# A change to a kernel

A Trainium2 kernel in raw Bass for eight cores. Each change is traced through the code before it is run; then its result is given, and at the end why.

## The inputs

From the reference program:

~~~python
D_MODEL = 2048
BATCH = 4
SEQ = 2048
DEPTH = 1
DEC_BATCH = 128
DEC_SEQ = 8
PAST_LEN = 8192
D_CONV = D_MODEL // 2
CONV_WIDTH = 3
HEAD_DIM = 64
N_HEADS = (D_MODEL // 2) // HEAD_DIM
N_KV_HEADS = N_HEADS // 4
GROUP = N_HEADS // N_KV_HEADS
D_ATTN = N_HEADS * HEAD_DIM
D_KV = N_KV_HEADS * HEAD_DIM
WINDOW = 128
NUM_BUCKETS = 32
MAX_DISTANCE = 128
D_FF = -(-8 * D_MODEL // (3 * 256)) * 256
EPS = 1e-6
SPLIT_SIZES = (D_CONV, D_CONV, D_CONV, D_ATTN, D_KV, D_KV, D_MODEL, D_MODEL)
D_IN_PROJ = 3 * D_CONV + D_ATTN + 2 * D_KV + 2 * D_MODEL
def setup_inputs(seed: int = 0) -> dict:
    key = jax.random.key(seed)
    ks = jax.random.split(key, 20)
    f32 = jnp.float32
    wc = min(WINDOW, PAST_LEN)
    def nrm(k, shape, scale):
        return jax.random.normal(k, shape, f32) * scale
    return {
        'x_prompt': nrm(ks[0], (BATCH, SEQ, D_MODEL), 1.0),
        'x_sample': nrm(ks[1], (DEC_BATCH, DEC_SEQ, D_MODEL), 1.0),
        'cache_k': nrm(ks[2], (DEPTH, DEC_BATCH, wc, N_KV_HEADS, HEAD_DIM), 1.0),
        'cache_v': nrm(ks[3], (DEPTH, DEC_BATCH, wc, N_KV_HEADS, HEAD_DIM), 1.0),
        'state_conv': nrm(ks[4], (DEPTH, DEC_BATCH, CONV_WIDTH - 1, D_CONV), 1.0),
        'rel_bias': nrm(ks[5], (NUM_BUCKETS, N_HEADS), 0.5),
        'w_in': nrm(ks[6], (DEPTH, D_MODEL, D_IN_PROJ), D_MODEL ** -0.5),
        'w_conv': nrm(ks[7], (DEPTH, CONV_WIDTH, D_CONV), CONV_WIDTH ** -0.5),
        'w_conv_out': nrm(ks[8], (DEPTH, D_CONV, D_MODEL), D_CONV ** -0.5),
        'sinks': nrm(ks[9], (DEPTH, N_HEADS), 0.5),
        'w_attn_out': nrm(ks[10], (DEPTH, D_ATTN, D_MODEL), D_ATTN ** -0.5),
        'w_o': nrm(ks[11], (DEPTH, D_MODEL, D_MODEL), D_MODEL ** -0.5),
        'g_mix': 1.0 + nrm(ks[12], (DEPTH, D_MODEL), 0.02),
        'g_ffn': 1.0 + nrm(ks[13], (DEPTH, D_MODEL), 0.02),
        'w_gate': nrm(ks[14], (DEPTH, D_MODEL, D_FF), D_MODEL ** -0.5),
        'w_up': nrm(ks[15], (DEPTH, D_MODEL, D_FF), D_MODEL ** -0.5),
        'w_down': nrm(ks[16], (DEPTH, D_FF, D_MODEL), D_FF ** -0.5),
        'g_final': 1.0 + nrm(ks[17], (D_MODEL,), 0.02),
    }
~~~

## The kernel

This version passes the check below. Parts that the changes do not touch are left out, as marked.

~~~python
import math
from contextlib import ExitStack
import numpy as np
import concourse.bass as bass
import concourse.mybir as mybir
from concourse.bass_utils import run_bass_kernel_spmd
F32 = mybir.dt.float32
BF16 = mybir.dt.bfloat16
AF = mybir.ActivationFunctionType
ALU = mybir.AluOpType
AX = mybir.AxisListType
D = 2048
DFF = 5632
DIN = 8704
NCORES = 8
# ... lines 16 to 18 left out
EXT = TR + 128
NSEQ = 16
EPS = 1e-6
NEG = -30000.0
KC = D // 128
NW = 6
# ... lines 25 to 41 left out
def build():
    nc = bass.Bass("TRN2", target_bir_lowering=False)
    def din(name, shape):
        return nc.dram_tensor(name, list(shape), F32, kind="ExternalInput").ap()
    def dout(name, shape):
        return nc.dram_tensor(name, list(shape), F32, kind="ExternalOutput").ap()
    x_ext = din("x_ext", [EXT, D])
# ... lines 49 to 51 left out
    w_in = din("w_in", [D, DIN])
# ... lines 53 to 59 left out
    g_mix = din("g_mix", [1, D])
    g_ffn = din("g_ffn", [1, D])
    g_fin = din("g_fin", [1, D])
    rel_ext = din("rel_ext", [33, 16])
# ... lines 64 to 67 left out
    ident_d = din("ident", [128, 128])
# ... lines 69 to 78 left out
    with stack:
        arena = stack.enter_context(nc.sbuf_tensor("arena", [128, SB_BYTES // 2], BF16))
        psum = stack.enter_context(nc.psum_tensor("psum", [128, 8, 512], F32))
        def sem(name):
            return stack.enter_context(nc.semaphore(name))
        def at(off, shape, dt):
            n = 4 if dt == F32 else 2
            for s in shape:
                n *= s
            assert off % 64 == 0 and off + n <= SB_BYTES, (off, shape)
            ap = arena[:, off // 2:(off + n) // 2]
            if dt == F32:
                ap = ap.bitcast(F32)
            if len(shape) == 2:
                ap = ap.rearrange("p (a b) -> p a b", a=shape[0])
            elif len(shape) == 3:
                ap = ap.rearrange("p (a b c) -> p a b c", a=shape[0], b=shape[1])
            return ap
        def bank(b):
            return psum[:, b, :]
        def bank16(b):
            return psum[:, b, :].bitcast(BF16)
        def bcast_rows(ap2d, n):
            return bass.AP(ap2d.tensor, ap2d.offset, [[0, n]] + [list(x) for x in ap2d.ap[1:]])
        g_bc = at(0, [D], F32)
        ident_f = at(8192, [128], F32)
        ident_b = at(8704, [128], BF16)
        sink_bc = at(8960, [16], F32)
        hsel = at(9024, [16], F32)
        hmask = at(9088, [1], F32)
        wcv = at(9152, [3, 8], F32)
        stat = at(9280, [64], F32)
        sink_col = at(9536, [1], F32)
        tmp16 = at(9600, [16], F32)
        bias_s = at(9664, [136], F32)
        rel = at(10240, [16], F32)
        tt = at(10304, [383], F32)
        tr = at(11840, [383], F32)
        W0 = 13824
        wslots = [at(W0 + i * 8192, [4096], BF16) for i in range(NW)]
        R0 = 63488
        def KB(x):
            return R0 + int(x * 1024)
        xnT = at(KB(0), [KC, EXT], BF16)
        qT = at(KB(40), [8, TR], BF16)
        aT = at(KB(58), [8, TR], BF16)
        kz = at(KB(76), [2, 2, EXT], BF16)
# ... lines 126 to 141 stand in the diff
        uo_p = at(L2 + 4800, [8, 2], F32)
        chal = at(L2 + 4864, [2], F32)
        uo_s = at(L2 + 4928, [8, 32], F32)
        scT = at(L2 + 5952, [8, 32], F32)
        csb = [at(L2 + 6976 + i * 2048, [512], F32) for i in range(2)]
        t1b = [at(L2 + 11072 + i * 2048, [512], F32) for i in range(2)]
        t2b = at(L2 + 15168, [512], F32)
        sct = at(KB(137), [1024], F32)
        cst_p = at(KB(137), [1024], F32)
        cst_s = at(KB(141), [1024], F32)
        kvo = [at(i * 2048, [512], F32) for i in range(2)]
        pn = at(4096, [NSEQ, 128], BF16)
        attnT = qT
        sbs = [at(KB(137) + i * 2048, [512], F32) for i in range(3)]
        pts = at(KB(143), [2, 2, 2 * 128], BF16).rearrange("p b u (k t) -> p b u k t", k=2)
        pbs = [at(10304 + i * 1024, [2, 256], BF16) for i in range(2)]
        pq = [at(12352 + i * 256, [128], BF16) for i in range(2)]
        hm_b = at(12864, [128], BF16)
        ptq = at(13120, [256], BF16)
        NVB = 10
        ckb = [at(W0 + q // 4 * 8192 + 6144 + q % 4 * 512, [256], BF16) for q in range(NSEQ)]
        vsb = [at(W0 + (4 + i // 2) * 8192 + 6144 + i % 2 * 1024, [2, 2, 128], BF16) for i in range(4)]
        vsb += [at(KB(96) + i * 1024, [2, 2, 128], BF16) for i in range(6)]
        kts = [at(KB(102) + i * 512, [2, 128], BF16) for i in range(2)]
        sbq = at(KB(103), [136], F32)
        mergedT = at(KB(76), [KC, TR], BF16)
        sg = [at(KB(112) + i * 2048, [512], F32) for i in range(4)]
        mm = [at(KB(120) + i * 2048, [512], F32) for i in range(4)]
        h_acc = at(KB(0), [9, D], F32)
        hnT = at(KB(76), [KC, TR], BF16)
        hn_b = [at(KB(112) + i * 4096, [D], BF16) for i in range(2)]
        hjunk = at(KB(120), [D], BF16)
        guT = [at(KB(112) + i * 9216, [4, TR], BF16) for i in range(2)]
        NSG = 4
        sgl = [at(KB(130) + i * 2048, [512], F32) for i in range(NSG)]
        yjunk = at(KB(138), [512], BF16)
# ... lines 178 to 184 stand in the diff
        loads += [(1, p_cb, (n // 2 + 1) * 3) for n in range(16)]
        loads += [(1 + n % 3 // 2, p_mg, (n // 3 + 1) * 24) for n in range(24)]
        loads += [(1, p_wo, (n // 2 + 1) * 9) for n in range(8)]
        PHASES = [("gu", 0)]
        for j in range(NJ - 2):
# ... lines 190 to 192 left out
        for kind, j in PHASES:
            if kind == "gu":
                W_GU[j] = len(loads)
                loads += [(1, p_gu, (j * 2 + n // 2 + 1) * 12) for n in range(4)]
            else:
                W_DN[j] = len(loads)
                loads += [(1, p_dn, j * 36 + (n + 1) * 18) for n in range(2)]
        landed = []
# ... lines 201 to 212 stand in the diff
        st_cst, st_kvo, st_win = sem("st_cst"), sem("st_kvo"), sem("st_win")
        p_l, v_t, v_m, a_e, v_r, v_n, p_t, a_p, p_o, a_o = (sem("at_" + n) for n in ("l", "t", "m", "e", "r", "n", "pt", "p", "po", "o"))
        ld_k, ld_v = sem("ld_k"), [sem(f"ld_v{i}") for i in range(NVB)]
        sp_b, sv_k, sv_t, sv_m, sv_p, sv_o, sa_e, sv_r, sv_n = (sem("sm_" + n) for n in ("b", "k", "t", "m", "p", "o", "e", "r", "n"))
        a_mg, v_mg = sem("a_mg"), sem("v_mg")
        h_in, v_wo = [sem(f"h_in{i}") for i in range(9)], sem("v_wo")
        c_g2, c_g3 = sem("c_g2"), sem("c_g3")
        m_sq, m_rs, m_xb, m_tp, m_ev0, m_ev1 = (sem("m_" + n) for n in ("sq", "rs", "xb", "tp", "ev0", "ev1"))
        a_gu, v_gu, v_dn = sem("a_gu"), sem("v_gu"), sem("v_dn")
        v_nr, v_mr, v_fr = sem("v_nr"), sem("v_mr"), sem("v_fr")
        f_sq, f_rs, f_y, st_y = sem("f_sq"), sem("f_rs"), sem("f_y"), [sem(f"st_y{i}") for i in range(4)]
        v_ns = sem("v_ns")
        NT2 = 36 * (NJ - 2)
        bank_read = []
        for kind, j in PHASES[:-2]:
            for n in range(12 if kind == "gu" else 36):
                if kind == "gu":
                    bank_read += [(a_gu, 12 * j + n + 1), (v_gu, 12 * j + n + 1)]
                else:
                    bank_read.append((v_dn, 36 * j + n + 1))
# ... lines 233 to 238 stand in the diff
            for x in (1, 2):
                main_read += [(a_cc, 3 * c + x + 1), (v_u, 3 * c + x + 1), (v_a, 3 * c + x + 1)]
        def cv_bank(c, r):
            return bank((24 + 7 * c + r) % 3)
        NQS, NCS = 35, 104
# ... lines 244 to 252 left out
        for kind, j in PHASES[:-1]:
            if kind == "gu":
                gate_bank += [(n + 2 * i) % 8 for i in range(12)]
                n += 24
            else:
                down_bank += [(n + i) % 8 for i in range(36)]
                n += 36
# ... lines 260 to 282 stand in the diff
            e.dma_start(out=vnp_out, in_=kvo[0][:, 256:512]).then_inc(st_kvo, 16)
            e.wait_ge(a_kvo, 2)
            for s in range(NSEQ):
                e.dma_start(out=ks_out[s, 120:128, :], in_=kvo[1][s * 8:(s + 1) * 8, 0:256]).then_inc(st_kvo, 16)
                e.dma_start(out=vs_out[s, 120:128, :], in_=kvo[1][s * 8:(s + 1) * 8, 256:512]).then_inc(st_kvo, 16)
# ... lines 288 to 294 left out
            for i in range(9):
                e.dma_start(out=h_acc[:, i, :], in_=x_ext[128 + i * 128:128 + (i + 1) * 128, :]).then_inc(h_in[i], 16)
            e.wait_ge(st_kvo, 16 * 34)
            e.dma_start(out=g_bc, in_=bcast_rows(g_ffn, 128)).then_inc(c_g2, 16)
            e.wait_ge(m_xb, 9)
            e.dma_start(out=g_bc, in_=bcast_rows(g_fin, 128)).then_inc(c_g3, 16)
# ... lines 301 to 314 left out
        def _(e):
            def slot(n):
                if n >= NW:
                    _, used, count = loads[n - NW]
                    e.wait_ge(used, count)
                return wslots[n % NW], w_in_sem[n % NW]
            def load(n, src, r0, nk, c0, ncols):
                t, s = slot(n)
                e.dma_start(out=t[:, 0:nk * ncols].rearrange("p (k n) -> p k n", k=nk),
                            in_=src[r0:r0 + nk * 128, c0:c0 + ncols].rearrange("(k p) n -> p k n", p=128)).then_inc(s, 16)
            def conv_load(c):
                for kh in range(2):
                    load(W_CONV + 2 * c + kh, w_in, kh * 1024, 8, CV0 + c * 384, 384)
            def cache_keys(q):
                e.dma_start(out=ckb[q], in_=ck[q]).then_inc(ld_k, 16)
            def cache_values(q):
                if q >= NVB:
                    e.wait_ge(sp_b, q - NVB + 5)
# ... lines 333 to 346 stand in the diff
                e.memset(pbs[i].rearrange("p u k -> p (u k)"), 0.0).then_inc(g_z, 1)
                e.memset(pq[i], 0.0).then_inc(g_z, 1)
            conv_load(0)
            conv_load(1)
            for q in range(NSEQ):
                cache_keys(q)
            conv_load(2)
            for i in range(4):
                e.memset(vsb[i].rearrange("p i u c -> p (i u c)"), 0.0).then_inc(g_z, 1)
            e.wait_ge(g_z, 12)
# ... lines 357 to 361 left out
            for i in range(4, NVB):
                e.memset(vsb[i].rearrange("p i u c -> p (i u c)"), 0.0).then_inc(g_z, 1)
            e.wait_ge(g_z, 8 + NVB)
# ... lines 365 to 381 left out
            for nb in range(4):
                load(W_O + 2 * nb, w_o, 0, 8, nb * 512, 512)
                load(W_O + 2 * nb + 1, w_o, 1024, 8, nb * 512, 512)
            for kind, j in PHASES:
                if kind == "gu":
                    for hp in range(2):
                        load(W_GU[j] + 2 * hp, w_g, 0, KC, j * 512 + hp * 256, 256)
                        load(W_GU[j] + 2 * hp + 1, w_u, 0, KC, j * 512 + hp * 256, 256)
                else:
                    for nh in range(2):
                        load(W_DN[j] + nh, w_d, j * 512, 4, nh * 1024, 1024)
        @block.tensor
        def _(e):
            def wait_load(n):
                e.wait_ge(w_in_sem[n % NW], landed[n])
            def wk(n, nk):
                return wslots[n % NW].rearrange("p (k n) -> p k n", k=nk)
            def group(out, pairs):
                last = len(pairs) - 1
# ... lines 401 to 467 stand in the diff
                if pos >= 3:
                    read, count = main_read[pos - 3]
                    e.wait_ge(read, count)
                pos += 1
                return bank((pos - 1) % 3)
            def half(out, pairs, h):
                for k in range(8 * h, 8 * h + 8):
                    l, r = pairs[k]
                    ins = e.matmul(out, lhsT=l, rhs=r, start=(k == 0), stop=(k == 15))
                return ins
            def q_pairs(m, g):
                r0, n = G3[g]
                w3 = wk(W_Q + m // 2, KC)
                return [(w3[:, k, m % 2 * 128:(m % 2 + 1) * 128], xnT[:, k, 128 + r0:128 + r0 + n]) for k in range(KC)]
            def c_pairs(c, j, e0, n):
                w = [wslots[(W_CONV + 2 * c + kh) % NW][:, 0:8 * 384].rearrange("p (k n) -> p k n", k=8) for kh in range(2)]
                return [(w[k // 8][:, k % 8, j * 128:(j + 1) * 128], xnT[:, k, e0:e0 + n]) for k in range(KC)]
            def queries(m, i):
                if i == 0 and m % 2 == 0:
                    wait_load(W_Q + m // 2)
                if i in (0, 2, 4):
                    queries.bank = main_bank()
                if i == 4:
                    group(queries.bank[:, 0:128], q_pairs(m, 2)).then_inc(p_q, 1)
                else:
                    ins = half(queries.bank, q_pairs(m, i // 2), i % 2)
                    if i % 2 == 1:
                        ins.then_inc(p_q, 1)
            def conv(c, i):
                if i == 0:
                    wait_load(W_CONV + 2 * c)
                    wait_load(W_CONV + 2 * c + 1)
                    bk = main_bank()
                    group(bk[:, 384:386], c_pairs(c, 1, 126, 2))
                    group(bk[:, 386:388], c_pairs(c, 2, 126, 2))
                    group(bk[:, 0:128], c_pairs(c, 1, 1152, 128))
                    group(bk[:, 128:256], c_pairs(c, 2, 1152, 128))
                    group(bk[:, 256:384], c_pairs(c, 0, 1152, 128)).then_inc(p_cb, 1)
# ... lines 506 to 509 left out
                ins = half(conv.bank, c_pairs(c, (1, 2, 0)[r], 128 + g * 512, 512), h)
                if h == 1:
                    ins.then_inc((p_cc, p_ch, p_cb)[r], 1)
            def logits(s):
                m, blk, i = att_pair(s)
# ... lines 515 to 520 stand in the diff
                if s >= 2:
                    e.wait_ge(v_t, s - 1)
                bk = bank(3 + s % 2).rearrange("p (u k) -> p u k", u=2)
                ins = e.matmul(bk[:, :, 1:256], lhsT=qT[:, m, blk * 128:(blk + 1) * 128], rhs=kz[:, i, :, blk * 128 + 1:blk * 128 + 256],
                               start=True, stop=(blk > 0))
                if blk == 0:
                    for u in range(2):
                        ins = e.matmul(bk[:, u, 1:128], lhsT=ident_b, rhs=hm_b[:, 0:127], start=False, stop=(u == 1))
                ins.then_inc(p_l, 1)
            def turn(s):
# ... lines 531 to 533 left out
                elif s == 0:
                    e.wait_ge(a_kvo, 2)
                    e.wait_ge(v_v, 10)
                for u in range(2):
                    for kk in range(2):
                        c0 = (s % 2) * 512 + (u * 2 + kk) * 128
                        ins = e.transpose(out=bank16(5)[:, c0:c0 + 128], in_=pbs[s % 2][:, u, kk * 128:(kk + 1) * 128], identity=ident_b)
                ins.then_inc(p_t, 1)
            def output(q):
# ... lines 543 to 545 left out
                for b2 in range(2):
                    m, blk, i = att_pair(2 * q + b2)
                    c0 = (q % 2) * 256 + b2 * 128
                    for n, (u, kk) in enumerate(((0, 0), (0, 1), (1, 0), (1, 1))):
                        ins = e.matmul(bank(6)[:, c0:c0 + 128], lhsT=vz[:, blk + kk, i, u, :], rhs=pts[:, b2, u, kk, :],
                                       start=(n == 0), stop=(n == 3))
                ins.then_inc(p_o, 1)
            def sample(v):
                if v == 0:
                    e.wait_ge(v_z, 2)
                    e.wait_ge(a_q, 32)
                    e.wait_ge(g_z, 8 + NVB)
# ... lines 558 to 567 left out
                if 0 <= q:
                    e.wait_ge(ld_v[q % NVB], 32 * (q // NVB + 1))
                    for i in range(2):
                        for u in range(2):
                            o = bank(7)[:, 392 + i * 32:424 + i * 32]
                            e.matmul(o, lhsT=vsb[q % NVB][:, i, u, :], rhs=q_cv(ptq[:, 0:128])[:, 4 * i:4 * i + 4, u, :], start=(u == 0), stop=False)
                            ins = e.matmul(o, lhsT=vz[:, 9, i, u, :], rhs=q_cv(ptq[:, 128:256])[:, 4 * i:4 * i + 4, u, :], start=False, stop=(u == 1))
                q = v - 3
                if 0 <= q < NSEQ:
                    e.wait_ge(sv_n, 2 * q + 2)
                    e.transpose(out=bank16(7)[:, 256:384], in_=pq[q % 2], identity=ident_b)
                    ins = e.transpose(out=bank16(7)[:, 384:512], in_=pn[:, q, :], identity=ident_b)
                q = v - 1
                if 0 <= q < NSEQ:
                    for i in range(2):
                        ins = e.matmul(bank(7)[:, 257:384], lhsT=qbd[:, q, i, :], rhs=kts[q % 2][:, i, 1:128], start=(i == 0), stop=(i == 1))
                    for i in range(2):
                        for u in range(2):
                            ins = e.matmul(bank(7)[:, 384:392], lhsT=qbd[:, q, i, :], rhs=kz[:, i, u, 1152 + q * 8:1160 + q * 8],
                                           start=(i + u == 0), stop=(i + u == 2))
                q = v
                if q < NSEQ:
                    for i in range(2):
                        ins = e.transpose(out=bank16(7)[:, i * 128:(i + 1) * 128], in_=ckb[q][:, i * 128:(i + 1) * 128], identity=ident_b)
# ... lines 592 to 612 left out
            for c in range(8):
                ins = e.transpose(out=bank(3 + c // 4)[0:2, (c % 4) * 128:(c % 4 + 1) * 128], in_=uo_p[:, c, :], identity=ident_f)
            ins.then_inc(p_st, 1)
            for c in range(8):
                ins = e.transpose(out=bank(5 + c // 4)[0:32, (c % 4) * 128:(c % 4 + 1) * 128], in_=uo_s[:, c, :], identity=ident_f)
# ... lines 618 to 659 left out
            for i in range(9):
# ... lines 661 to 664 left out
                for c in range(KC):
                    o = bank16((i % 2) * 2 + c // 8)[:, (c % 8) * 128:(c % 8 + 1) * 128]
                    ins = e.transpose(out=o, in_=hn_b[i % 2][:, c * 128:(c + 1) * 128], identity=ident_b)
                ins.then_inc(m_tp, 1)
# ... lines 669 to 671 left out
            def next_bank():
                nonlocal pos
                if pos >= 8:
                    read, count = bank_read[pos - 8]
                    e.wait_ge(read, count)
                pos += 1
                return bank((pos - 1) % 8)
            def gate_up(j):
                for mi in range(4):
                    n = W_GU[j] + 2 * (mi // 2)
                    ms = slice(mi % 2 * 128, (mi % 2 + 1) * 128)
                    for gi, (r0, w) in enumerate(G3):
                        for u in range(2):
                            if mi % 2 == 0 and gi == 0:
                                wait_load(n + u)
                            bk = next_bank()
                            group(bk[:, 0:w], [(wk(n + u, KC)[:, k, ms], hnT[:, k, r0:r0 + w]) for k in range(KC)]).then_inc(p_gu, 1)
# ... lines 689 to 693 left out
            for kind, j in PHASES[:-2]:
                if kind == "gu":
                    gate_up(j)
                else:
                    e.wait_ge(v_gu, 12 * (j + 1))
                    for nb in range(4):
                        if nb % 2 == 0:
                            wait_load(W_DN[j] + nb // 2)
                        for i in range(9):
                            group(next_bank(), list(zip(rows(j, i), wd(j, nb)))).then_inc(p_dn, 1)
# ... lines 704 to 706 left out
            for i in range(9):
                if i % 4 == 0:
                    e.wait_ge(v_gu, 12 * NJ - 2 + i // 4)
                for nb in range(4):
                    group(next_bank(), list(zip(rows(NJ - 2, i) + rows(NJ - 1, i), wd(NJ - 2, nb) + wd(NJ - 1, nb)))).then_inc(p_dn, 1)
# ... lines 712 to 740 stand in the diff
                if g < 2:
                    e.activation(out=qT[:, m, g * 512:(g + 1) * 512], in_=bk, func=AF.Identity, scale=0.125).then_inc(a_q, 1)
                    return
                for u in range(2):
                    ps = slice(u * 64, (u + 1) * 64)
                    e.activation(out=qbd[ps, :, m // 4, m * 16 + u * 8:m * 16 + u * 8 + 8], in_=v3(bk[ps, 0:128]),
                                 func=AF.Identity, scale=0.125).then_inc(a_q, 1)
            def conv(c, i):
# ... lines 749 to 752 left out
                if i in (1, 3, 9):
                    if n >= 2:
                        e.wait_ge(v_u, n - 1)
                    if x == 0:
                        e.wait_ge(p_cb, n + 1)
                        e.activation(out=csb[n % 2][:, 0:128], in_=cv_bank(c, 0)[:, 0:128], func=AF.Identity).then_inc(a_cc, 1)
                    else:
                        e.wait_ge(p_cc, 2 * c + x)
                        e.activation(out=csb[n % 2], in_=cv_bank(c, 3 * x - 2), func=AF.Identity).then_inc(a_cc, 1)
                else:
# ... lines 763 to 765 left out
                    if x == 0:
                        e.activation(out=v3(t1b[n % 2][:, 0:128]), in_=us[:, :, 0:8], func=AF.Identity, scale=wcv[:, 0, c:c + 1]).then_inc(a_t1, 1)
                    else:
                        e.activation(out=t1b[n % 2], in_=ubuf[:, off:off + 512], func=AF.Identity, scale=wcv[:, 0, c:c + 1]).then_inc(a_t1, 1)
            def weights(s):
                st = 32 + s % 3 * 4
                for u in range(2):
# ... lines 773 to 775 left out
                    e.activation(out=sb, in_=sb, func=AF.Exp, bias=stat[:, st + u:st + u + 1],
                                 accum_out=stat[:, st + 2 + u:st + 3 + u]).then_inc(a_e, 1)
            def turned(q):
# ... lines 779 to 781 left out
                e.activation(out=pts.rearrange("p b u k t -> p (b u k t)"), in_=bank16(5), func=AF.Identity).then_inc(a_p, 1)
            def output(r):
                e.wait_ge(p_o, 2 * r + 2)
                m, b0 = r // 2, r % 2 * 512
                e.activation(out=attnT[:, m, b0:b0 + 512], in_=bank(6), func=AF.Identity).then_inc(a_o, 1)
# ... lines 787 to 820 left out
            def square2(i):
# ... lines 822 to 824 left out
                e.activation(out=hjunk, in_=h_acc[:, i, :], func=AF.Square, accum_out=stat[:, 16 + i:17 + i]).then_inc(m_sq, 1)
                e.wait_ge(m_sq, i + 1)
                e.activation(out=stat[:, 16 + i:17 + i], in_=stat[:, 16 + i:17 + i], func=AF.Sqrt, scale=1.0 / D, bias=EPS).then_inc(m_rs, 1)
            def evict2(i):
                e.wait_ge(m_tp, i + 1)
                e.activation(out=hnT[:, 0:8, i * 128:(i + 1) * 128], in_=bank16((i % 2) * 2).rearrange("p (c t) -> p c t", c=8),
                             func=AF.Identity).then_inc(m_ev0, 1)
# ... lines 832 to 844 left out
            def sums(i):
                for nb in range(4):
# ... lines 847 to 849 left out
                    e.activation(out=yjunk, in_=h_acc[:, i, nb * 512:(nb + 1) * 512], func=AF.Square,
                                 accum_out=ysum[:, i, nb:nb + 1]).then_inc(f_sq, 1)
            def root(i):
                e.wait_ge(v_ns, i + 1)
                e.activation(out=stat[:, 54 + i:55 + i], in_=stat[:, 54 + i:55 + i], func=AF.Sqrt, scale=1.0 / D, bias=EPS).then_inc(f_rs, 1)
            for i in range(9):
                sums(i)
# ... lines 857 to 889 stand in the diff
            def scale(i):
# ... lines 891 to 942 stand in the diff
                ins = e.memset(bank(b).rearrange("p (u k) -> p u k", u=2)[:, :, 0:1], 0.0)
            ins.then_inc(v_z, 1)
            e.memset(bank(7)[:, 256:257], 0.0).then_inc(v_z, 1)
            def taps(n, c, u0, u1, u2, t1, t2):
                e.wait_ge(a_t1, n + 1)
                e.scalar_tensor_tensor(out=t2, in0=u1, scalar=wcv[:, 1, c:c + 1], in1=t1, op0=ALU.mult, op1=ALU.add).then_inc(v_s1, 1)
                e.wait_ge(v_s1, n + 1)
                e.scalar_tensor_tensor(out=t1, in0=u2, scalar=wcv[:, 2, c:c + 1], in1=t2, op0=ALU.mult, op1=ALU.add).then_inc(v_s2, 1)
            def conv(c, i):
                if i == 1:
                    n, bk = 3 * c, cv_bank(c, 0)
                    e.wait_ge(a_cc, n + 1)
                    e.tensor_copy(out=chal, in_=bk[:, 384:386]).then_inc(v_hal, 1)
                    e.tensor_copy(out=us[:, :, 0:2], in_=scT[:, c, :].rearrange("p (s j) -> p s j", j=2)).then_inc(v_hal, 1)
                    e.tensor_tensor(out=us[:, :, 2:10], in0=v3(csb[n % 2][:, 0:128]), in1=v3(bk[:, 128:256]), op=ALU.mult).then_inc(v_u, 1)
# ... lines 958 to 960 left out
                    e.tensor_tensor(out=ubuf[:, 0:2], in0=chal, in1=bk[:, 386:388], op=ALU.mult)
                elif i == 3:
                    n, bk = 3 * c, cv_bank(c, 0)
# ... lines 964 to 968 left out
                    e.tensor_tensor(out=aT[:, c, TP:TR], in0=t1b[n % 2][:, 0:128], in1=bk[:, 256:384], op=ALU.mult).then_inc(v_a, 1)
                elif i in (5, 11):
# ... lines 971 to 974 left out
                    e.tensor_tensor(out=ubuf[:, 2 + off:514 + off], in0=csb[n % 2], in1=cv_bank(c, 3 * x - 1), op=ALU.mult).then_inc(v_u, 1)
# ... lines 976 to 1142 left out
def host_inputs(x_prompt, x_sample, cache_k, cache_v, state_conv, rel_bias, w_in, w_conv, w_conv_out,
                sinks, w_attn_out, w_o, g_mix, g_ffn, w_gate, w_up, w_down, g_final, cores=range(NCORES)):
    f = lambda a: np.ascontiguousarray(np.asarray(a, dtype=np.float32))
    T, Trev = _bucket_tables()
    rel_ext = np.concatenate([f(rel_bias), np.full((1, 16), NEG, np.float32)], axis=0)
    hsel = np.zeros((128, 16), np.float32)
# ... lines 1149 to 1152 left out
    rel_ext = np.ascontiguousarray(rel_ext[:, perm])
# ... lines 1154 to 1168 left out
    for c in cores:
        b, half = c // 2, c % 2
        x_ext = np.zeros((EXT, D), np.float32)
# ... lines 1172 to 1215 left out
~~~

## The check

Each version is built for the chip and then run in the instruction-level simulator with its race detector on. The run must end, and the outputs must be finite and agree with the reference within bounds. A version can fail by a data race, a semaphore race, a deadlock, NaN or inf, wrong values, a read of memory that it has not written, or a refusal by the build. The simulator fills memory that was never written with NaN and refuses most reads of bytes that still belong to an earlier tile. The race detector takes semaphore waits and drains, with what follows from them, as order. Queue order serves between TensorE's matmuls and transposes, except in the row-tile case below; on another engine it does not order a compute instruction's write after an earlier compute instruction's read, whatever the distance. It also counts as data races, when nothing orders them, two engines on one PSUM bank and 32-partition quadrant, reads included; two matmuls from different row tiles of one tiling mode into one bank and quadrant; and two Pool instructions in which different Q7 cores both read or both write the same 16 partitions, the cores being counted from each operand's start partition. A wait on an engine's compute instruction covers its earlier compute instructions. Most reads of SBUF or PSUM bytes last written under another tensor's name are refused, padding included.

## Change 1, to the kernel above

~~~diff
--- before.py
+++ after.py
@@ -126,16 +126,18 @@
         vz = at(KB(86), [10, 2, 2 * 128], BF16).rearrange("p t i (u c) -> p t i u c", u=2)
         bias_p = at(KB(96), [16, 256], F32)
         qbd = at(KB(112), [NSEQ, 2, 128], BF16)
-        xt = [at(KB(112) + i * 8192, [D], F32) for i in range(3)]
-        xn_b = [at(KB(58) + i * 4096, [D], BF16) for i in range(2)]
-        xjunk = at(KB(66), [D], BF16)
-        tt_b = at(KB(70), [383], BF16)
-        tr_b = at(KB(70) + 768, [383], BF16)
-        rel_h = at(KB(70) + 1536, [16], BF16)
-        rel_l = at(KB(70) + 1600, [16], BF16)
-        rel_t = at(KB(70) + 1664, [16], F32)
-        lt_h = at(KB(70) + 1728, [8, 128], BF16)
-        lt_l = at(KB(70) + 3776, [8, 128], BF16)
+        NX = 6
+        xt = [at(KB(x), [D], F32) for x in (40, 48, 112, 120, 128, 136)]
+        xn_b = [at(KB(58) + i * 4096, [D], BF16) for i in range(3)]
+        xjunk = at(KB(70), [D], BF16)
+        tt_b = at(KB(56), [383], BF16)
+        tr_b = at(KB(56) + 768, [383], BF16)
+        rel_h = at(KB(56) + 1536, [16], BF16)
+        rel_l = at(KB(56) + 1600, [16], BF16)
+        rel_t = at(KB(56) + 1664, [16], F32)
+        rel_j = at(KB(56) + 1792, [16], F32)
+        lt_h = at(KB(74), [8, 128], BF16)
+        lt_l = at(W0 + 5 * 8192, [8, 128], BF16)
         L2 = KB(120)
         ubuf = at(L2, [TP + 2], F32)
         us = at(L2 + 4160, [NSEQ, 10], F32)
@@ -178,7 +180,7 @@
         ysum = at(KB(139), [9, 4], F32)
         yt = [at(KB(76) + i * 8192, [D], F32) for i in range(4)]
         K0, V0, Q0, CV0, GC0, GA0 = 0, 256, 512, 1536, 4608, 6656
-        W_K, W_V, W_Q, W_CONV, W_MRG, W_O = 0, 1, 2, 6, 22, 46
+        W_V, W_K, W_Q, W_CONV, W_MRG, W_O = 0, 1, 2, 6, 22, 46
         p_v, p_q, p_cb, p_mg, p_wo, p_gu, p_dn = (sem("p_" + n) for n in ("v", "q", "cb", "mg", "wo", "gu", "dn"))
         loads = [(1, p_v, 10)] * 2
         loads += [(1, p_q, (n + 1) * 6) for n in range(4)]
@@ -201,12 +203,12 @@
         for n, (k, _, _) in enumerate(loads):
             landed.append(16 * k + (landed[n - NW] if n >= NW else 0))
         w_in_sem = [sem(f"w_landed{i}") for i in range(NW)]
-        x_in = [sem(f"x_in{i}") for i in range(3)]
+        x_in = [sem(f"x_in{i}") for i in range(NX)]
         c_g, c_id, c_sk, c_hs, c_hm, c_tt, c_tr, c_rel = (sem("c_" + n) for n in ("g", "id", "sk", "hs", "hm", "tt", "tr", "rel"))
         c_wcv, c_sc = sem("c_wcv"), sem("c_sc")
         v_setup = sem("v_setup")
         n_sq, n_rs, n_xb, n_tp, n_ev0, n_ev1 = (sem("n_" + n) for n in ("sq", "rs", "xb", "tp", "ev0", "ev1"))
-        b_mm, b_cp = sem("b_mm"), sem("b_cp")
+        b_mm, b_cp, g_lt = sem("b_mm"), sem("b_cp"), sem("g_lt")
         p_st, v_st, p_k, a_k, v_k, v_v, a_kvo, a_q, v_z, g_z = (sem(n) for n in ("p_st", "v_st", "p_k", "a_k", "v_k", "v_v", "a_kvo", "a_q", "v_z", "g_z"))
         p_cc, p_ch, a_cc, a_t1, v_hal, v_u, v_s1, v_s2, v_a, v_uo = (sem("cv_" + n) for n in ("cc", "ch", "ac", "t1", "hal", "u", "s1", "s2", "a", "uo"))
         v_cst = sem("v_cst")
@@ -233,6 +235,14 @@
         bank_read += [(v_dn, NT2 + n + 1) for n in range(36)]
         G3 = [(0, 512), (512, 512), (1024, 128)]
         E3 = [(0, 512), (512, 512), (1024, 256)]
+        HEAD = {-1: [("b", r) for r in range(4)], 0: [("b", 4), ("b", 5)], 1: [("b", 6), ("b", 7), ("v", 0)],
+                2: [("b", 8), ("v", 1)], 3: [("v", 2)], 4: [("k", 0)], 5: [("k", 1)], 6: [("v", 3), ("v", 4)],
+                7: [("v", 5), ("v", 6)], 8: [("k", 2)], 9: [("k", 3), ("v", 7), ("k", 4), ("k", 5), ("v", 8), ("v", 9)]}
+        head_bank, head_read = {}, []
+        for i in range(-1, 10):
+            for kind, n in HEAD[i]:
+                head_bank[kind, n] = 4 + len(head_read) % 4
+                head_read.append({"b": [(b_cp, n + 1)], "v": [(v_v, n + 1)], "k": [(a_k, n + 1), (v_k, n + 1)]}[kind])
         main_read = [(a_q, 4 * m + d) for m in range(8) for d in (1, 2, 4)]
         for c in range(8):
             main_read.append((v_a, 3 * c + 1))
@@ -260,23 +270,27 @@
         block = stack.enter_context(nc.Block())
         @block.sync
         def _(e):
-            for i in range(2):
-                e.dma_start(out=xt[i], in_=x_ext[i * 128:(i + 1) * 128, :]).then_inc(x_in[i], 16)
-            e.dma_start(out=g_bc, in_=bcast_rows(g_mix, 128)).then_inc(c_g, 16)
-            e.dma_start(out=ident_f, in_=ident_d).then_inc(c_id, 16)
+            def x_load(i):
+                if i >= NX:
+                    e.wait_ge(n_xb, i - NX + 1)
+                e.dma_start(out=xt[i % NX], in_=x_ext[i * 128:(i + 1) * 128, :]).then_inc(x_in[i % NX], 16)
+            e.dma_start(out=rel[0:33], in_=rel_ext).then_inc(c_rel, 16)
             e.dma_start(out=tt[0:33], in_=ttab).then_inc(c_tt, 16)
             e.dma_start(out=tr[0:33], in_=trev).then_inc(c_tr, 16)
-            e.dma_start(out=rel[0:33], in_=rel_ext).then_inc(c_rel, 16)
+            x_load(0)
+            e.dma_start(out=ident_f, in_=ident_d).then_inc(c_id, 16)
             e.dma_start(out=sink_bc, in_=bcast_rows(sinks, 128)).then_inc(c_sk, 16)
+            e.dma_start(out=g_bc, in_=bcast_rows(g_mix, 128)).then_inc(c_g, 16)
+            x_load(1)
+            x_load(2)
             e.dma_start(out=hsel, in_=hsel_d).then_inc(c_hs, 16)
             e.dma_start(out=hmask, in_=hmask_d).then_inc(c_hm, 16)
-            for i in range(2, 10):
-                if i >= 3:
-                    e.wait_ge(n_xb, i - 2)
-                e.dma_start(out=xt[i % 3], in_=x_ext[i * 128:(i + 1) * 128, :]).then_inc(x_in[i % 3], 16)
+            for i in range(3, 10):
+                x_load(i)
             for j in range(3):
                 e.dma_start(out=wcv[:, j, :], in_=w_conv[j:j + 1, :].rearrange("o (c p) -> p (o c)", p=128),
                             allow_slow_non_contiguous=True).then_inc(c_wcv, 16)
+            e.wait_ge(n_xb, 6)
             e.dma_start(out=sct[0:32], in_=sc).then_inc(c_sc, 16)
             e.wait_ge(a_kvo, 1)
             e.dma_start(out=knp_out, in_=kvo[0][:, 0:256]).then_inc(st_kvo, 16)
@@ -333,14 +347,19 @@
                 for u in range(2):
                     e.dma_start(out=vsb[q % NVB][:, :, u, u * 64:(u + 1) * 64],
                                 in_=cv[q].rearrange("p (i u d) -> p i u d", i=2, u=2)[:, :, u, :]).then_inc(ld_v[q % NVB], 16)
+            load(W_V, w_in, 0, KC, V0, 256)
+            e.memset(lt_h[0:33], 0.0).then_inc(g_lt, 1)
+            e.memset(lt_l[0:33], 0.0).then_inc(g_lt, 1)
+            e.memset(vz.rearrange("p t i u c -> p (t i u c)"), 0.0).then_inc(g_z, 1)
+            e.memset(kz.rearrange("p i u t -> p (i u t)"), 0.0).then_inc(g_z, 1)
+            e.wait_ge(x_in[3], 16)
             load(W_K, w_in, 0, KC, K0, 256)
-            load(W_V, w_in, 0, KC, V0, 256)
+            e.wait_ge(x_in[9 % NX], 16 * 2)
+            e.wait_ge(b_mm, 9)
             for qp in range(4):
                 load(W_Q + qp, w_in, 0, KC, Q0 + qp * 256, 256)
-            e.memset(kz.rearrange("p i u t -> p (i u t)"), 0.0).then_inc(g_z, 1)
-            e.memset(vz.rearrange("p t i u c -> p (t i u c)"), 0.0).then_inc(g_z, 1)
             e.wait_ge(n_xb, 10)
-            e.wait_ge(v_setup, 28)
+            e.wait_ge(v_setup, 26)
             e.memset(qbd.rearrange("p s i r -> p (s i r)"), 0.0).then_inc(g_z, 1)
             e.memset(pn.rearrange("p s r -> p (s r)"), 0.0).then_inc(g_z, 1)
             for i in range(2):
@@ -401,67 +420,69 @@
                 for k, (l, r) in enumerate(pairs):
                     ins = e.matmul(out, lhsT=l, rhs=r, start=(k == 0), stop=(k == last))
                 return ins
-            def bias_chunk(r):
-                if r >= 4:
-                    e.wait_ge(b_cp, r - 3)
-                bk = bank(4 + r % 4)
+            head = 0
+            def bias_chunk(bk, r):
                 for sl in range(32):
                     s = r * 32 + sl
                     for j, rl_ in enumerate((rel_h, rel_l)):
                         ins = e.matmul(bk[:, sl * 16:(sl + 1) * 16], lhsT=tt_b[0:33, 255 - s:255 - s + 128],
                                        rhs=rl_[0:33, :], start=(j == 0), stop=(j == 1))
                 ins.then_inc(b_mm, 1)
-            def bias_sample():
-                e.wait_ge(b_cp, 5)
-                bk = bank(4)
+            def bias_sample(bk):
+                e.wait_ge(v_setup, 23)
                 for (c0, n, t0) in ((0, 128, 127), (128, 8, 255)):
                     for t_ in range(8):
                         for j, lt_ in enumerate((lt_h, lt_l)):
                             ins = e.matmul(bk[:, c0:c0 + n], lhsT=lt_[0:33, t_, :], rhs=tr_b[0:33, t0 - t_:t0 - t_ + n],
                                            start=(t_ == 0 and j == 0), stop=(t_ == 7 and j == 1))
                 ins.then_inc(b_mm, 1)
-            e.wait_ge(v_setup, 28)
-            for i in range(10):
-                e.wait_ge(n_xb, i + 1)
-                if i >= 2:
-                    e.wait_ge(n_ev0, i - 1)
-                    e.wait_ge(n_ev1, i - 1)
-                for c in range(KC):
-                    o = bank16((i % 2) * 2 + c // 8)[:, (c % 8) * 128:(c % 8 + 1) * 128]
-                    ins = e.transpose(out=o, in_=xn_b[i % 2][:, c * 128:(c + 1) * 128], identity=ident_b)
-                ins.then_inc(n_tp, 1)
-                if i < 8:
-                    bias_chunk(i)
-                elif i == 8:
-                    bias_sample()
-            e.wait_ge(n_ev0, 10)
-            e.wait_ge(n_ev1, 10)
-            e.wait_ge(b_cp, 9)
+            def head_work(kind, n):
+                nonlocal head
+                if head >= 4:
+                    for read, count in head_read[head - 4]:
+                        e.wait_ge(read, count)
+                head += 1
+                bk = bank(head_bank[kind, n])
+                if kind == "b":
+                    if n < 8:
+                        bias_chunk(bk, n)
+                    else:
+                        bias_sample(bk)
+                elif kind == "k":
+                    if n == 0:
+                        wait_load(W_K)
+                    e0, ne = E3[n // 2]
+                    e.wait_ge(n_ev0, (e0 + ne) // 128)
+                    e.wait_ge(n_ev1, (e0 + ne) // 128)
+                    group(bk[:, 0:ne], [(wk(W_K, KC)[:, k, n % 2 * 128:(n % 2 + 1) * 128], xnT[:, k, e0:e0 + ne]) for k in range(KC)]).then_inc(p_k, 1)
+                else:
+                    if n == 0:
+                        wait_load(W_V)
+                    e.wait_ge(n_ev0, n + 1)
+                    e.wait_ge(n_ev1, n + 1)
+                    if n >= 8:
+                        group(bk[:, 0:256], [(xnT[:, k, n * 128:(n + 1) * 128], wk(W_K, KC)[:, k, :]) for k in range(KC)])
+                    group(bk[:, 256:512], [(xnT[:, k, n * 128:(n + 1) * 128], wk(W_V, KC)[:, k, :]) for k in range(KC)]).then_inc(p_v, 1)
+            e.wait_ge(v_setup, 5)
+            for i in range(-1, 10):
+                if i >= 0:
+                    if i == 0:
+                        e.wait_ge(v_setup, 7)
+                    e.wait_ge(n_xb, i + 1)
+                    if i >= 2:
+                        e.wait_ge(n_ev0, i - 1)
+                        e.wait_ge(n_ev1, i - 1)
+                    for c in range(KC):
+                        o = bank16((i % 2) * 2 + c // 8)[:, (c % 8) * 128:(c % 8 + 1) * 128]
+                        ins = e.transpose(out=o, in_=xn_b[i % 3][:, c * 128:(c + 1) * 128], identity=ident_b)
+                    ins.then_inc(n_tp, 1)
+                for kind, n in HEAD[i]:
+                    head_work(kind, n)
             e.wait_ge(c_sc, 16)
             for c in range(8):
-                ins = e.transpose(out=bank(7)[:, c * 32:(c + 1) * 32], in_=sct[0:32, c * 128:(c + 1) * 128],
+                ins = e.transpose(out=bank(3)[:, c * 32:(c + 1) * 32], in_=sct[0:32, c * 128:(c + 1) * 128],
                                   identity=ident_f[0:32, 0:32])
             ins.then_inc(p_st, 1)
-            wait_load(W_K)
-            for i in range(2):
-                for g, (e0, n) in enumerate(E3):
-                    u = 3 * i + g
-                    if u >= 4:
-                        e.wait_ge(a_k, u - 3)
-                        e.wait_ge(v_k, u - 3)
-                    group(bank(3 + u % 4)[:, 0:n], [(wk(W_K, KC)[:, k, i * 128:(i + 1) * 128], xnT[:, k, e0:e0 + n]) for k in range(KC)]).then_inc(p_k, 1)
-            wait_load(W_V)
-            for i in range(10):
-                u = 6 + i
-                if u - 4 < 6:
-                    e.wait_ge(a_k, u - 3)
-                    e.wait_ge(v_k, u - 3)
-                else:
-                    e.wait_ge(v_v, u - 9)
-                bk = bank(3 + u % 4)
-                if i >= 8:
-                    group(bk[:, 0:256], [(xnT[:, k, i * 128:(i + 1) * 128], wk(W_K, KC)[:, k, :]) for k in range(KC)])
-                group(bk[:, 256:512], [(xnT[:, k, i * 128:(i + 1) * 128], wk(W_V, KC)[:, k, :]) for k in range(KC)]).then_inc(p_v, 1)
             pos = 0
             def main_bank():
                 nonlocal pos
@@ -515,6 +536,7 @@
                 if blk == 0:
                     e.wait_ge(a_q, 4 * m + 2)
                 if s == 0:
+                    e.wait_ge(v_setup, 26)
                     e.wait_ge(a_k, 6)
                     e.wait_ge(v_k, 6)
                     e.wait_ge(v_z, 1)
@@ -712,29 +734,35 @@
         @block.scalar
         def _(e):
             def square(i):
-                e.wait_ge(x_in[i % 3], 16 * (i // 3 + 1))
-                e.activation(out=xjunk, in_=xt[i % 3], func=AF.Square, accum_out=stat[:, i:i + 1]).then_inc(n_sq, 1)
+                e.wait_ge(x_in[i % NX], 16 * (i // NX + 1))
+                e.activation(out=xjunk, in_=xt[i % NX], func=AF.Square, accum_out=stat[:, i:i + 1]).then_inc(n_sq, 1)
                 e.wait_ge(n_sq, i + 1)
                 e.activation(out=stat[:, i:i + 1], in_=stat[:, i:i + 1], func=AF.Sqrt, scale=1.0 / D, bias=EPS).then_inc(n_rs, 1)
             def evict(i):
                 e.wait_ge(n_tp, i + 1)
                 e.activation(out=xnT[:, 0:8, i * 128:(i + 1) * 128], in_=bank16((i % 2) * 2).rearrange("p (c t) -> p c t", c=8),
                              func=AF.Identity).then_inc(n_ev0, 1)
+            def head_read_out(kind, n):
+                if kind == "k":
+                    e0, ne = E3[n // 2]
+                    if n == 0:
+                        e.wait_ge(g_z, 2)
+                    e.wait_ge(p_k, n + 1)
+                    e.activation(out=kz[0:64, n % 2, 0, e0:e0 + ne], in_=bank(head_bank["k", n])[0:64, 0:ne], func=AF.Identity).then_inc(a_k, 1)
+                elif kind == "v" and n >= 8:
+                    e.wait_ge(n_xb, 10)
+                    e.wait_ge(p_v, n + 1)
+                    e.activation(out=kvo[n - 8], in_=bank(head_bank["v", n]), func=AF.Identity).then_inc(a_kvo, 1)
+            e.wait_ge(c_rel, 16)
+            e.activation(out=rel_j[0:33], in_=rel[0:33], func=AF.Square)
             square(0)
             for i in range(11):
                 if i + 1 < 10:
                     square(i + 1)
                 if i >= 1:
                     evict(i - 1)
-            e.wait_ge(g_z, 1)
-            e.wait_ge(n_xb, 10)
-            for u in range(6):
-                e0, n = E3[u % 3]
-                e.wait_ge(p_k, u + 1)
-                e.activation(out=kz[0:64, u // 3, 0, e0:e0 + n], in_=bank(3 + u % 4)[0:64, 0:n], func=AF.Identity).then_inc(a_k, 1)
-            for i in (8, 9):
-                e.wait_ge(p_v, i + 1)
-                e.activation(out=kvo[i - 8], in_=bank(3 + (6 + i) % 4), func=AF.Identity).then_inc(a_kvo, 1)
+                    for kind, n in HEAD[i - 1]:
+                        head_read_out(kind, n)
             def queries(m, g):
                 bk = bank((3 * m + g) % 3)
                 e.wait_ge(p_q, 3 * m + g + 1)
@@ -857,33 +885,32 @@
                 root(i)
         @block.vector
         def _(e):
-            e.wait_ge(c_id, 16)
-            e.tensor_copy(out=ident_b, in_=ident_f).then_inc(v_setup, 1)
-            e.wait_ge(c_sk, 16)
-            e.wait_ge(c_hs, 16)
-            e.tensor_tensor(out=tmp16, in0=sink_bc, in1=hsel, op=ALU.mult).then_inc(v_setup, 1)
+            e.wait_ge(c_rel, 16)
+            e.tensor_copy(out=rel_h[0:33], in_=rel[0:33]).then_inc(v_setup, 1)
+            e.wait_ge(v_setup, 1)
+            e.tensor_copy(out=rel_t[0:33], in_=rel_h[0:33]).then_inc(v_setup, 1)
             e.wait_ge(v_setup, 2)
-            e.tensor_reduce(out=sink_col, in_=tmp16, axis=AX.X, op=ALU.add).then_inc(v_setup, 1)
+            e.tensor_tensor(out=rel_t[0:33], in0=rel[0:33], in1=rel_t[0:33], op=ALU.subtract).then_inc(v_setup, 1)
+            e.wait_ge(v_setup, 3)
+            e.tensor_copy(out=rel_l[0:33], in_=rel_t[0:33]).then_inc(v_setup, 1)
             e.wait_ge(c_tt, 16)
             e.tensor_copy(out=tt_b[0:33], in_=tt[0:33]).then_inc(v_setup, 1)
             e.wait_ge(c_tr, 16)
             e.tensor_copy(out=tr_b[0:33], in_=tr[0:33]).then_inc(v_setup, 1)
-            e.wait_ge(c_rel, 16)
-            e.tensor_copy(out=rel_h[0:33], in_=rel[0:33]).then_inc(v_setup, 1)
-            e.wait_ge(v_setup, 6)
-            e.tensor_copy(out=rel_t[0:33], in_=rel_h[0:33]).then_inc(v_setup, 1)
-            e.wait_ge(v_setup, 7)
-            e.tensor_tensor(out=rel_t[0:33], in0=rel[0:33], in1=rel_t[0:33], op=ALU.subtract).then_inc(v_setup, 1)
-            e.wait_ge(v_setup, 8)
-            e.tensor_copy(out=rel_l[0:33], in_=rel_t[0:33]).then_inc(v_setup, 1)
-            e.memset(lt_h[0:33], 0.0).then_inc(v_setup, 1)
-            e.memset(lt_l[0:33], 0.0).then_inc(v_setup, 1)
-            e.wait_ge(v_setup, 11)
+            e.wait_ge(c_id, 16)
+            e.tensor_copy(out=ident_b, in_=ident_f).then_inc(v_setup, 1)
+            e.wait_ge(g_lt, 2)
+            e.wait_ge(v_setup, 4)
             for lt_, rl_ in ((lt_h, rel_h), (lt_l, rel_l)):
                 for t_ in range(8):
                     e.tensor_copy(out=lt_[0:33, t_, :].rearrange("p (h t) -> p h t", t=8)[:, :, t_], in_=rl_[0:33, :]).then_inc(v_setup, 1)
-            e.wait_ge(c_hm, 16)
-            e.tensor_scalar(out=hm_b, in0=ident_f, scalar1=0.0, scalar2=hmask[:, 0:1], op0=ALU.mult, op1=ALU.add).then_inc(v_setup, 1)
+            def setup_rest():
+                e.wait_ge(c_hs, 16)
+                e.tensor_tensor(out=tmp16, in0=sink_bc, in1=hsel, op=ALU.mult).then_inc(v_setup, 1)
+                e.wait_ge(v_setup, 24)
+                e.tensor_reduce(out=sink_col, in_=tmp16, axis=AX.X, op=ALU.add).then_inc(v_setup, 1)
+                e.wait_ge(c_hm, 16)
+                e.tensor_scalar(out=hm_b, in0=ident_f, scalar1=0.0, scalar2=hmask[:, 0:1], op0=ALU.mult, op1=ALU.add).then_inc(v_setup, 1)
             def root(i):
                 e.wait_ge(n_rs, i + 1)
                 e.reciprocal(out=stat[:, i:i + 1], in_=stat[:, i:i + 1]).then_inc(v_nr, 1)
@@ -891,52 +918,65 @@
                 if i == 0:
                     e.wait_ge(c_g, 16)
                 e.wait_ge(v_nr, i + 1)
-                if i >= 2:
-                    e.wait_ge(n_tp, i - 1)
-                e.scalar_tensor_tensor(out=xn_b[i % 2], in0=xt[i % 3], scalar=stat[:, i:i + 1], in1=g_bc, op0=ALU.mult, op1=ALU.mult).then_inc(n_xb, 1)
+                if i >= 3:
+                    e.wait_ge(n_tp, i - 2)
+                e.scalar_tensor_tensor(out=xn_b[i % 3], in0=xt[i % NX], scalar=stat[:, i:i + 1], in1=g_bc, op0=ALU.mult, op1=ALU.mult).then_inc(n_xb, 1)
             def evict(i):
                 e.wait_ge(n_tp, i + 1)
                 e.tensor_copy(out=xnT[:, 8:16, i * 128:(i + 1) * 128],
                               in_=bank16((i % 2) * 2 + 1).rearrange("p (c t) -> p c t", c=8)).then_inc(n_ev1, 1)
             def bias_rows(r):
                 e.wait_ge(b_mm, r + 1)
-                bk = bank(4 + r % 4).rearrange("p (s h) -> p h s", h=16)
+                bk = bank(head_bank["b", r]).rearrange("p (s h) -> p h s", h=16)
                 if r == 0:
+                    e.wait_ge(c_sk, 16)
                     e.tensor_copy(out=bias_p[:, :, 0], in_=sink_bc)
                     e.tensor_copy(out=bias_p[:, :, 1:32], in_=bk[:, :, 1:32]).then_inc(b_cp, 1)
                 else:
                     e.tensor_copy(out=bias_p[:, :, r * 32:r * 32 + 32], in_=bk).then_inc(b_cp, 1)
             def bias_sample():
                 e.wait_ge(b_mm, 9)
-                e.tensor_copy(out=bias_s[:, 1:136], in_=bank(4)[:, 1:136])
+                e.tensor_copy(out=bias_s[:, 1:136], in_=bank(head_bank["b", 8])[:, 1:136])
+                e.wait_ge(v_setup, 25)
                 e.tensor_copy(out=bias_s[:, 0:1], in_=sink_col).then_inc(b_cp, 1)
-            root(0)
+            def head_read_out(kind, n):
+                if kind == "b":
+                    if n < 8:
+                        bias_rows(n)
+                    else:
+                        bias_sample()
+                    return
+                bk = bank(head_bank[kind, n])
+                if kind == "k":
+                    e0, ne = E3[n // 2]
+                    if n == 0:
+                        e.wait_ge(g_z, 2)
+                    e.wait_ge(p_k, n + 1)
+                    e.tensor_copy(out=kz[64:128, n % 2, 1, e0:e0 + ne], in_=bk[64:128, 0:ne]).then_inc(v_k, 1)
+                    return
+                if n == 0:
+                    e.wait_ge(g_z, 1)
+                e.wait_ge(p_v, n + 1)
+                if n >= 8:
+                    e.wait_ge(a_kvo, n - 7)
+                for h in range(2):
+                    ins = e.tensor_copy(out=vz[:, n, :, h, h * 64:(h + 1) * 64],
+                                        in_=bk[:, 256:512].rearrange("p (i u d) -> p i u d", i=2, u=2)[:, :, h, :])
+                ins.then_inc(v_v, 1)
+            head_read_out("b", 0)
             for i in range(11):
                 if i < 10:
+                    root(i)
                     scale(i)
-                if i + 1 < 10:
-                    root(i + 1)
-                if i < 8:
-                    bias_rows(i)
-                elif i == 8:
-                    bias_sample()
                 if i >= 1:
                     evict(i - 1)
+                if i == 1:
+                    setup_rest()
+                for kind, n in HEAD[i - 1]:
+                    if (kind, n) != ("b", 0):
+                        head_read_out(kind, n)
             e.wait_ge(p_st, 1)
-            e.tensor_copy(out=scT, in_=bank(7)[:, 0:256].rearrange("p (c j) -> p c j", c=8)).then_inc(v_st, 1)
-            e.wait_ge(g_z, 2)
-            for u in range(6):
-                e0, n = E3[u % 3]
-                e.wait_ge(p_k, u + 1)
-                e.tensor_copy(out=kz[64:128, u // 3, 1, e0:e0 + n], in_=bank(3 + u % 4)[64:128, 0:n]).then_inc(v_k, 1)
-            for i in range(10):
-                e.wait_ge(p_v, i + 1)
-                if i >= 8:
-                    e.wait_ge(a_kvo, i - 7)
-                for h in range(2):
-                    ins = e.tensor_copy(out=vz[:, i, :, h, h * 64:(h + 1) * 64],
-                                        in_=bank(3 + (6 + i) % 4)[:, 256:512].rearrange("p (i u d) -> p i u d", i=2, u=2)[:, :, h, :])
-                ins.then_inc(v_v, 1)
+            e.tensor_copy(out=scT, in_=bank(3)[:, 0:256].rearrange("p (c j) -> p c j", c=8)).then_inc(v_st, 1)
             e.wait_ge(v_v, 10)
             e.wait_ge(v_st, 1)
             for b in (3, 4):
~~~

### Trace

1. Hunks in order.
   - Layout: `xt` grows to six 8 KB tiles at KB 40, 48, 112, 120, 128, 136. `xn_b` becomes three at KB 58–70 and `xjunk` moves to KB 70. The small bias operands move to KB 56, `lt_h` to KB 74, `lt_l` into weight slot 5, and `rel_j` is new.
   - `W_V, W_K` swap slots 0 and 1.
   - `x_in` has six semaphores; `g_lt` is new.
   - `HEAD`, `head_bank` and `head_read` schedule 25 works over banks 4–7.
   - Sync queue: reordered loads, `n_xb, 6` before `sct`.
   - Pool: memsets of lt, vz and kz, paced loads, `v_setup, 26`.
   - TensorE: K, V and bias work is interleaved with the transposes; `sct` goes to bank 3; logits wait `v_setup, 26`.
   - ScalarE: a warm-up Square, K and kvo readouts in the loop.
   - VectorE: setup reordered, `setup_rest`, readouts in the loop.

2. Space. TR is 1152 and EXT 1280 by the neighbouring offsets (xnT is 16·1280·2 = 40 KB, qT 8·1152·2 = 18 KB). `xt[0..1]` fill KB 40–56. The small operands end at 56 KB + 1792 + 64 = 1856 bytes, below KB 58. `xn_b` 58–70, `xjunk` 70–74 and `lt_h` 74–76 end exactly at kz. `xt[5]` ends at KB 144, below the end of `pts` at 145. No two live early buffers overlap except `sct` (137–141) with `xt[5]`.

3. Does the `sct` DMA overwrite `xt[5]` too soon? `xt[5]` holds only tile 5, since 11 does not exist. `e.wait_ge(n_xb, 6)` covers scale(5), and that follows root(5), n_rs and square(5). Both readers are done.

4. x ring. `x_load(6)` waits n_xb ≥ 1, and load 9 waits n_xb ≥ 4; each names the previous tile of that slot (0 and 3). Square 9 waits `x_in[3]` ≥ 32. Pool's `x_in[3]` ≥ 16 can be met only by tile 3's DMA, because tile 9's is issued after n_xb 4, which itself needed that 16. No partial counts mix.

5. `xn_b` ring: scale(3) waits `n_tp, 1`, so tile 0 has been transposed; scale(9) waits n_tp ≥ 7, so tile 6, the slot's last user, has been transposed. Transposes use `xn_b[i % 3]`, which matches.

6. v_setup recount: rel_h 1, rel_t 2, subtract 3, rel_l 4, tt_b 5, tr_b 6, ident_b 7, sixteen lt copies to 23, tmp16 24, sink_col 25, hm_b 26. TensorE waits 5 for the chunks, 7 before the transposes, 23 for the sample bias and 26 for hm_b; each number fits. No printed wait for 28 remains, and unprinted ones cannot be seen.

7. `hm_b` (12864) lies over `tr` (11840–13372), which tr_b's copy reads on the same engine. The Trainium skill says VectorE program order alone does not make a read-after-write safe, and the check wants a wait for a write after a read as well. `e.wait_ge(v_setup, 24)` before hm_b covers increment 6. Pool's pbs and pq memsets over tt and tr wait 26. `sink_bc` in `setup_rest` is covered by the earlier `c_sk` wait in `bias_rows(0)`.

8. lt tiles: Pool memsets raise g_lt to 2; VectorE waits it and v_setup 4. `lt_l` in slot 5 is then overwritten by load 5 (`W_Q + 3`), after `e.wait_ge(b_mm, 9)`, whose ninth increment is the sample bias, the only reader.

9. Bank table by index: b0–b3 4,5,6,7; b4 4, b5 5, b6 6, b7 7; v0 4, b8 5, v1 6, v2 7; k0 4, k1 5, v3 6, v4 7; v5 4, v6 5, k2 6, k3 7; v7 4, k4 5, k5 6, v8 7, v9 4. That is 25 works, in the same order on TensorE. Each waits for its own bank's reader four back: v0 waits b_cp 5, k0 waits v_v 1, v5 waits a_k 1 and v_k 1, v9 waits v_v 8. Counts within a kind ascend in list order, so each wait means the intended work.

10. Can ScalarE and VectorE collide on a head bank? K readouts use partitions 0–63 and 64–127, which are different quadrants; the Trainium skill says different quadrants of one bank run clean. For v8 and v9 VectorE waits `a_kvo, n - 7` before reading. No conflict.

11. Handover after the head. k4 waits n_ev0 and n_ev1 ≥ 10, so banks 0–3 are drained before `sct` writes bank 3 and before main_bank's first three unguarded banks. VectorE's memsets of banks 3, 4 and 7 follow v_v 10 and v_st 1, which cover the scT read and, through a_kvo, ScalarE's reads. Banks 5 and 6 (k4, k5) are guarded by a_k 6 and v_k 6 in logits.

12. The removed TensorE wait `b_cp, 9`: is bias_p still ordered before later readers? k1 is index 13 and waits index 9, which is b8, hence b_cp 9. Order kept.

13. Deadlock, first trips. Chunks b0–b3 need only v_setup 5. VectorE waits g_lt 2, issued by Pool ahead of any wait in the printed lines, then b_mm 1. root(0) and scale(0) give n_xb 1; TensorE transposes tile 0, then b4 and b5 wait b_cp 1 and 2. At i=1 v0 needs n_ev 1, from evict(0) in VectorE trip 1, which precedes that trip's HEAD[0].

14. Middle: TensorE i=7 needs n_xb 8, which scale(7) gives at the start of VectorE trip 7; v6 needs n_ev 7 from evict(6), placed before HEAD[6] in that trip. k2 at i=8 needs n_ev 8 from evict(7) in trip 8. Last: k4 needs evict(9), first in trip 10 on both readers; v8 needs k3's readout and v9 needs v7's, both earlier in every list. Pool waits x_in[3] 32 and b_mm 9 only after issuing W_V, W_K and the lt, vz and kz memsets, which are all that head work needs. No cycle.

15. Swapped memsets: vz is g_z 1 and kz is g_z 2. VectorE waits 1 for the first v and 2 for the first k, and ScalarE waits 2. The total stays 8 + NVB because lt uses g_lt.

16. Later reuse. qT overwrites `xt[0..1]`, tt_b and rel_h from ScalarE after p_q; TensorE by then waited n_xb 10, v_setup 23 and its own bias matmuls. `rel_j` carries no increment, but square(0)'s n_sq wait on the same engine covers it. aT over xn_b, xjunk and lt_h comes from VectorE after n_tp 10, n_rs 10 and b_mm 9. kvo over g_bc waits n_xb 10. scT lies in `xt[3]`; n_tp 10 implies n_xb 10. ScalarE's qbd write shows no g_z wait in the printed helper; its callers are left out, and the old head's g_z wait there was only 1, so the diff weakens nothing.

17. Slots 0 and 1 are released by p_v 10, which is v9, the last head group and after every W_K use. K slicing `n % 2`, `n // 2` matches kz's indices, and values are computed as before.

18. Weighing: no race, cycle or wrong index was found. The riskiest new access is the W_Q + 3 load over `lt_l`, closed by `e.wait_ge(b_mm, 9)`; next is bank 3 for `sct`, closed by k4's n_ev1 ≥ 10. The forecast is a pass, with the unprinted lines as the remaining risk.

Verdict before the run: it passes the check (chance of passing: 85 in 100).

### Result

The version passed the check. It also gave the right result on a Trainium2 chip.

## Why change 1 passed

A near version failed with a data race:

~~~text
RaceCondition: Single-core race (core 0)
WRITE(arena) without proper synchronization with prior op WRITE(arena) which is Activation instruction #1, but this WRITE is only synchronized with Activation instructions through #0.
Prior Instruction I-14349 : ACT Activation out=[dt.bfloat16@arena_set+67584:[[106240, 33], [1, 16]]] in=[dt.float32@arena_set+2560:[[53120, 33], [1, 16]], 0, 1, 0] func=ActivationFunctionType.Square 
[cut]
~~~

From that version to this one:

~~~diff
--- before.py
+++ after.py
@@ -136,4 +136,5 @@
         rel_l = at(KB(56) + 1600, [16], BF16)
         rel_t = at(KB(56) + 1664, [16], F32)
+        rel_j = at(KB(56) + 1792, [16], F32)
         lt_h = at(KB(74), [8, 128], BF16)
         lt_l = at(W0 + 5 * 8192, [8, 128], BF16)
@@ -754,5 +755,5 @@
                     e.activation(out=kvo[n - 8], in_=bank(head_bank["v", n]), func=AF.Identity).then_inc(a_kvo, 1)
             e.wait_ge(c_rel, 16)
-            e.activation(out=xjunk[0:33, 0:16], in_=rel[0:33], func=AF.Square)
+            e.activation(out=rel_j[0:33], in_=rel[0:33], func=AF.Square)
             square(0)
             for i in range(11):
~~~

The change adds a ScalarE instruction with no increment in front of the tile loop: `e.activation(out=rel_j[0:33], in_=rel[0:33], func=AF.Square)`. `square(0)` follows after waiting only for `x_in[0]`, so nothing orders it after that warm-up write. The line that keeps this right is `rel_j = at(KB(56) + 1792, [16], F32)`. It begins 64 bytes after `rel_t` ends and stops at KB(56) + 1856, so `square(0)` touches none of its bytes.

The near version wrote `xjunk[0:33, 0:16]` instead. Its message names that Square: element 67584 of the bf16 arena is byte 135168, which is KB(70), the start of `xjunk`; its input, element 2560 in F32, is byte 10240, `rel`. The message as printed does not name the later WRITE, but the code leaves only `square(0)`'s: it is the next write of `xjunk`, and every later write of those bytes follows a wait on `n_sq` or on something that follows it.

The deciding rule comes from the check and the message: on ScalarE, queue order does not order two writes. The Trainium skill calls that queue strict FIFO, yet the detector still asks for a wait.

Later, `qT` covers the bytes of `rel_j`. By then VectorE, whose copy into `attnT` writes those bytes, has waited on ScalarE's `n_rs`, and a wait on a compute instruction covers that engine's earlier compute instructions.

The trace in hindsight. Step 16 is true but bears only on what comes after that wait, since `square(0)` writes `xjunk` before its own `n_sq` wait: "`rel_j` carries no increment, but square(0)'s n_sq wait on the same engine covers it". Step 2 holds what decided it, because it placed the buffer apart from `xjunk`; step 18 ranked other accesses as riskier. Step 2 is false in "No two live early buffers overlap except `sct` (137–141) with `xt[5]`": `hm_b` at 12864 lies inside `tr` (11840–13372), and `lt_l` lies in weight slot 5, as steps 7 and 8 themselves say. The other recounted numbers hold. The pass settles for the simulator the doubts resting on left-out lines: an unprinted wait for 28 in step 6, and the callers and g_z wait for the `qbd` write in step 16.

To carry over. When a warm-up instruction without an increment is put ahead of a loop on ScalarE, check that its output bytes are not written by the next instruction before a wait covers it; queue order does not satisfy the detector for two writes.
